# A change to a kernel

A Trainium2 kernel in raw Bass. Each change is traced through the code before it is run; then its result is given, and at the end why.

## The inputs

From the reference program:

~~~python
D_MODEL = 1024
BATCH = 1
SEQ = 256
DEPTH = 2
GRID_W = 64
CTX_LEN = 256
N_MIXERS = 2
N_A_LAYERS = (DEPTH + 1) // 2
N_B_LAYERS = DEPTH // 2
D_FF = 2816
N_MOD = 9
EPS = 1e-6
ROPE_BASE = 10000.0
Q_BLOCK = 128
NEG_INF = -1e30
A_HEADS = 8
A_HEAD_DIM = 64
A_V_DIM = 2 * A_HEAD_DIM
A_QKV_COLS = 3 * A_HEADS * A_V_DIM
A_WIDTH = A_HEADS * A_V_DIM
B_Q_HEADS = 16
B_KV_HEADS = 4
B_HEAD_DIM = 64
B_GROUP = B_Q_HEADS // B_KV_HEADS
B_QKV_COLS = (B_Q_HEADS + 2 * B_KV_HEADS) * B_HEAD_DIM
B_WIDTH = B_Q_HEADS * B_HEAD_DIM
WINDOW = 128
BAND_BLOCK = 128
DEPTH_2 = 1
N_HEADS_DIL = 6
N_HEADS_MOBA = 6
N_HEADS_MEM = 4
N_HEADS_MIX = N_HEADS_DIL + N_HEADS_MOBA + N_HEADS_MEM
HEAD_DIM = D_MODEL // N_HEADS_MIX
W_DIL = N_HEADS_DIL * HEAD_DIM
W_MOBA = N_HEADS_MOBA * HEAD_DIM
W_MEM = N_HEADS_MEM * HEAD_DIM
MIX_WIDTH = W_DIL + W_MOBA + W_MEM
IN_WIDTH = 3 * W_DIL + 3 * W_MOBA + W_MEM
DIL_CONFIGS = ((128, 1), (512, 4), (2048, 16))
MOBA_BLOCK = 256
MOBA_TOPK = 3
def setup_inputs(seed=0):
    out = dict(first_inputs(seed))
    for name, value in second_inputs(seed + 1).items():
        if name != "x":
            out[name + "_2"] = value
    return out
def setup_inputs(seed=0):
    import zlib
    import numpy as np
    out = dict(_drawn_inputs(seed))
    spreads = {}
    factors = {'a_q_gain': 2.822,
     'a_k_gain': 2.705,
     'b_q_gain': 7.103,
     'b_k_gain': 7.031,
     'b_sink': 8.0,
     'qg_dil_2': 5.651,
     'kg_dil_2': 5.344,
     'qg_moba_2': 5.583,
     'kg_moba_2': 5.316,
     'qg_mem_2': 4.609,
     'kg_mem_2': 4.853,
     'g_memtok_2': 3.481,
     'og_dil_2': 15.614,
     'og_moba_2': 15.169,
     'og_mem_2': 20.372,
     'g_ffn_2': 11.875}
    for name, (base, spread) in spreads.items():
        noise = np.random.default_rng([zlib.crc32(name.encode()), seed]).standard_normal(out[name].shape)
        drawn = base * np.exp(spread * noise) if base else spread * noise
        out[name] = jnp.asarray(drawn.astype(out[name].dtype))
    for name, factor in factors.items():
        out[name] = (out[name] * factor).astype(out[name].dtype)
    return out
~~~

## The kernel

This version passes the check below. Parts that the changes do not touch are left out, as marked.

~~~python
from contextlib import ExitStack
import concourse.bass as bass
from concourse import mybir
F32 = mybir.dt.float32
F32R = mybir.dt.float32r
U32 = mybir.dt.uint32
ACT = mybir.ActivationFunctionType
ALU = mybir.AluOpType
AX_X = mybir.AxisListType.X
P = 128
D = 1024
KC = D // P
NT = 256
HALVES = 2
FC = 22
WO_T = 3
R = 4
AHEAD = 3
HEAD = 64
EPS = 1e-6
NEG = -1.0e30
SCALE = HEAD ** -0.5
LAM_INIT = 0.2
N_MOD = 9
ADA_CHUNKS = N_MOD * KC
ADA_TILES = 4
STRIP = 32
ADA_PART = (14, 12, 10)
ADA_ORDER = (0, 2, 1, 3)
ADA_HOST = (("wi0", 10), ("pair_a", 2), ("wi1", 10), ("wi2", 10))
START_BATCHES = 2
BATCH = {host: START_BATCHES + n for n, (host, _) in enumerate(ADA_HOST)}
BATCH_MAX = 10
SIDE_ADDS = 4 * ADA_TILES
C_AT = 2 * (BATCH_MAX - 1)
EXPERT_CHUNKS = 128
TOPK = 16
# ... lines 38 to 44 stand in the diff
POOL_LOWS = (range(0, 13), range(17, 27))
UPDATES = (("LC", 1), ("LC", 2), ("LC", 1), ("LC", 1), ("L", 0), ("L", 0), ("L", 0))
SMALL = {}
_at = 0
for _name, _n in (("a_q", 1), ("a_k", 1), ("a_sub", 1), ("b_q", 1), ("b_k", 1), ("dil_q", 1), ("dil_k", 1),
                  ("moba_q", 1), ("moba_k", 1), ("mem_q", 1), ("mem_k", 1), ("g_mix", KC), ("g_mem", KC),
                  ("og", KC), ("g_ffn", KC), ("one", 1), ("pick", 2 * KC - 1), ("sink", 16), ("lam", 4 * HEAD), ("c", 2 * KC),
                  ("ada_b", 2 * ADA_CHUNKS)):
    SMALL[_name] = (_at, _n)
    _at += _n
N_SMALL = _at
def stream_plan():
    at, first = 0, {}
    for name, n in (("ada0", ADA_TILES * ADA_PART[0]), ("wi0", 2 * FC), ("wo0", KC * WO_T), ("qkv_a", 24),
                    ("ada1", ADA_TILES * ADA_PART[1]), ("out_a", KC),
                    ("wi1", 2 * FC), ("wo1", KC * WO_T), ("wi2", 2 * FC), ("wo2", KC * WO_T),
                    ("qkv_b", 12), ("ada2", ADA_TILES * ADA_PART[2]), ("out_b", KC), ("wi3", 2 * FC), ("wo3", KC * WO_T),
                    ("proj_c", 24), ("out_c", KC), ("peer_q", PEER_ROWS), ("peer", 2 * EXPERT_CHUNKS)):
        assert at % R == 0 and n % R == 0
        first[name] = at
        at += n
    return first, at
FIRST, N_TILES = stream_plan()
def hosted_groups():
    at, got = len(ADA_ORDER), {}
    for host, n in ADA_HOST:
        got[host] = range(at, at + n)
        at += n
    assert at == sum(ADA_PART)
    assert all(n <= BATCH_MAX for _, n in ADA_HOST)
    return got
HOSTED = hosted_groups()
def ring_plan():
    at, first = 0, {}
    for name, n in (("wi0", 2 * FC), ("wo0", KC * WO_T), ("qkv_a", 24),
                    ("pair_a", ADA_TILES * len(HOSTED["pair_a"])), ("out_a", KC),
                    ("wi1", 2 * FC), ("wo1", KC * WO_T), ("wi2", 2 * FC), ("wo2", KC * WO_T),
                    ("qkv_b", 12), ("out_b", KC), ("wi3", 2 * FC), ("wo3", KC * WO_T),
                    ("proj_c", 24), ("out_c", KC), ("peer_q", PEER_ROWS), ("peer", 2 * EXPERT_CHUNKS)):
        assert at % R == 0 and n % R == 0
        first[name] = at
        at += n
# ... lines 87 to 92 stand in the diff
    return t - max(0, min(t, ADA_TO) - ADA_FROM)
def ada_source(g):
    part = 0 if g < ADA_PART[0] else 1 if g < ADA_PART[0] + ADA_PART[1] else 2
    return FIRST[f"ada{part}"] + ADA_TILES * (g - sum(ADA_PART[:part]))
def program(nc, w_stream, x_in, mem_in, small_in, const_in, rope_in, fan_in, mask_in, bias_in, sub_in, gelu_dram, out):
    with ExitStack() as ctx:
        def sb(name, shape, at, dt=F32):
            return nc.alloc_sbuf_tensor_at(name, shape, dt, offset=at)
        def sem(name):
            return ctx.enter_context(nc.semaphore(name))
        KB = 1024
        base = 1152
        raw = sb("raw", [P, R, D], base)
        w_hi = sb("w_hi", [P, R, D], base + 16 * KB, F32R)
        w_lo = sb("w_lo", [P, R, D], base + 32 * KB, F32R)
        X = sb("X", [P, HALVES, KC, NT], base + 48 * KB)
        H = sb("H", [P, HALVES, 2, KC, NT], base + 64 * KB, F32R)
        x_squares = sb("x_squares", [P, KC, 2 * NT], base + 64 * KB)
        gates_at = base + 80 * KB
        arena = base + 96 * KB
        scratch = arena + 88 * KB
        act_hi = sb("act_hi", [P, FC, 2 * NT], arena, F32R)
        act_lo = sb("act_lo", [P, FC, 2 * NT], arena + 44 * KB, F32R)
        Q = sb("Q", [P, KC, 2 * NT], arena)
        K = sb("K", [P, KC, 2 * NT], arena + 16 * KB)
        V = sb("V", [P, 4, D], arena + 32 * KB)
        Qc = sb("Qc", [P, KC, NT], arena)
        Kc = sb("Kc", [P, KC, NT], arena + 8 * KB)
        Vc = sb("Vc", [P, 2, D], arena + 16 * KB)
        bias = sb("bias", [P, 12, 2, NT], arena + 24 * KB)
        pT = sb("pT", [P, 2, 2 * D], arena + 48 * KB)
# ... lines 124 to 128 left out
        S = sb("S", [P, 2, PEER_ROWS, P], arena + 8 * KB)
# ... lines 130 to 180 left out
        bank = [ctx.enter_context(nc.psum_tensor(f"bank{n}", [P, 512], F32)) for n in range(8)]
# ... lines 182 to 189 left out
        raw_loaded = [sem(f"raw_loaded{s}") for s in range(R)]
# ... lines 191 to 213 left out
        z_ready = sem("z_ready")
        y_ready = sem("y_ready")
# ... lines 216 to 230 left out
        def of(stage, name):
            key = f"{stage}_{name}"
            if key not in stage_sems:
                stage_sems[key] = sem(key)
            return stage_sems[key]
# ... lines 236 to 238 left out
        def h_ap(kind, c, halves):
            return H[:, :, kind, c, :] if halves == "LC" else H[:, "LC".index(halves), kind, c, :]
# ... lines 241 to 255 left out
        for name, halves, groups, src, (scale, shift), summed in (
# ... lines 257 to 261 left out
                ("post1", "L", whole, x_src("L"), modulated(1, 6, 7), True),
                ("mix_c", "L", whole, x_src("L"), gain("g_mix"), True),
                ("og_c", "L", [([0, 1, 2], 3 * P), ([3, 4, 5], 3 * P), ([6, 7], 2 * P)], lambda c: Qc[:, c, :],
                 gain("og"), False),
                ("ffn_c", "L", whole, x_src("L"), gain("g_ffn"), True)):
# ... lines 267 to 292 left out
        def sums_before(u):
            return sum(2 if late(n) else 1 for n in range(u))
        def half_cols(half):
            return slice(0, NT) if half == "L" else slice(NT, 2 * NT) if half == "C" else slice(0, 2 * NT)
        def squares_of(m):
            return stage_sq[:, 0, :] if m == 0 else stage_raw[:, m % 2, :]
        def late_bank(u, m, half):
            return bank[4 + m % 4] if half == "L" else bank[4 + m - (KC - late(u))]
        def sums_bank(half):
            return bank[3] if half == "C" else bank[0]
        def next_splits(stage, u, m):
            per = WO_T if stage[:2] == "wo" else 1
            tiles = [RING[stage] + per * m + k + AHEAD for k in range(per)]
            if not late(u) or m < KC - 1:
                return tiles, []
            now = 1 if per > 1 else 0
            return tiles[:now], tiles[now:]
        def late_count(u, m):
            return sum(late(n) for n in range(u)) + m - (KC - late(u)) + 1
        def norm_done(name):
            return NORMS[name]["chunk_at"] + (2 * KC if NORMS[name]["by_halves"] else KC)
        def tile_list(*parts):
            got = []
            for kind, n, halves, gain_name, roped, to in parts:
                got += [dict(kind=kind, halves=halves, gain=gain_name, rope=roped, to=to, c=c) for c in range(n)]
            y = z = r = 0
            for t in got:
                t["y"] = y = y + (t["kind"] == "n")
                t["z"] = z = z + (t["kind"] != "n" or t["rope"])
                t["r"] = r = r + (t["kind"] != "n")
            return got
# ... lines 324 to 336 stand in the diff
            "pair_a": dict(proj="qkv_a", units=[(p, q) for p in range(KC) for q in range(4)], per=4),
            "pair_b": dict(proj="qkv_b", units=[(p, q) for p in range(KC) for q in range(2)], per=2),
            "pair_c": dict(proj="proj_c", units=[(p, q) for p in range(KC) for q in range(2)], per=2),
        }
        LAG = 2
        EARLY_HEADS = range(0, KC - 1)
        LATE_HEADS = range(KC - 1, KC)
        units_a = PAIRS["pair_a"]["units"]
        ada_step = {4 * k // 3: k for k in range(2 * len(HOSTED["pair_a"]))}
        ada_end = max(ada_step)
        def turn_bank(u):
            return bank[4 if u % 2 == 0 else 7]
        def head_bank(c):
            return bank[c % 4]
        def values_due(u, late):
            return (u - LAG - late) // 4 - 1 if u > LAG + late and (u - LAG - late) % 4 == 0 else None
        def ada_group(pair, u):
            groups = HOSTED[pair]
            return groups[u // 2] if u < 2 * len(groups) else None
        def batch_after(pair, u, k):
            return pair in HOSTED and u - k == (ada_end if pair == "pair_a" else 2 * len(HOSTED[pair]) - 1)
        def after_ada(pair):
            return [RING["out_a"] + n for n in range(AHEAD)] if pair == "pair_a" else []
        def ada_half(u):
            return range(2 * (u % 2), 2 * (u % 2) + 2)
        def ada_first(g):
            return RING["pair_a"] + ADA_TILES * (g - HOSTED["pair_a"][0])
        STRIPS = {"wi0": bank[4], "pair_a": bank[5], "wi1": bank[4], "wi2": bank[4]}
        def batch_rows(host):
            return stage_sq[:, 0, :] if host[:2] == "wi" else ada_rows[:, :]
        def selector(n):
# ... lines 368 to 377 left out
        def wi_steps(engine, f, step, unrolled=False):
            n, last = hosts(f), FC // 2
# ... lines 380 to 383 left out
            elif n > 1:
# ... lines 385 to 390 left out
            if rest < last:
                with engine.Fori(rest, last) as i:
                    step(i, None, False)
        def value_bank(pair, p):
            return bank[6 + p % 2 if pair == "pair_c" else 6]
        def unit_keys(pair, q):
            if pair == "pair_a":
                return (0, 512) if q < 2 else (NT, 512)
            return (0, 512) if pair == "pair_b" else (0, NT)
        def proj_bank(k):
            return bank[(1, 6, 7)[k % 3]]
        block = ctx.enter_context(nc.Block())
        @block.sync
        def _(sp):
            for to, src in ((small[:, :], small_in), (consts[:, :, :], const_in)):
                sp.dma_start(to, src).then_inc(in_loaded, 16)
            stages = sorted(RING, key=RING.get)
            def source(stage):
                return ada_source(HOSTED[stage][0]) if stage in HOSTED and stage.startswith("pair") else FIRST[stage]
            def fetch(to, n):
                return sp.dma_start(to, w_stream[bass.ds(n, 1)].rearrange("o p n -> p (o n)"))
            def load_tile(stage, at, i=0):
                if isinstance(i, int):
                    at, i = at + R * i, 0
                t = RING[stage] + at
                s = t % R
                if not isinstance(i, int):
                    if is_ada(t):
                        sp.wait_ge(tile_used, t + 1 - R + R * i)
                    else:
                        sp.wait_ge(lo_ready, split_at(t) + 1 - R + R * i)
                elif t >= R:
                    if is_ada(t - R):
# ... lines 424 to 430 stand in the diff
                if isinstance(j, int) and j == 0 and half == 0:
                    sp.wait_ge(hl_ready, norm_done(("pre0", "post0", "pre1")[f]))
                if not (isinstance(j, int) and added + SIDE_ADDS * j == 0):
                    sp.wait_ge(side_added, added + SIDE_ADDS * j)
                for k in range(2):
                    fetch(ada_side[:, k, :], ada_source(groups[0]) + 2 * half + k + ADA_TILES * j
                          ).then_inc(side_loaded[k], 16)
            def load_wi(f, i, side):
                for s in range(R):
                    load_tile(f"wi{f}", s, i)
                    if side is not None and s % 2 == 1:
                        load_side(f, side, s // 2)
            sp.dma_start(X[:, :, :, :], x_in).then_inc(x_loaded, 16)
            for n, g in enumerate(ADA_ORDER):
                for k in range(ADA_TILES):
                    fetch(ada_start[:, ADA_TILES * n + k, :], ada_source(g) + k).then_inc(ada_in[n], 16)
                if n == 1:
                    for s in range(AHEAD):
                        load_tile("wi0", s)
            sp.wait_ge(ada_in[len(ADA_ORDER) - 1], 16 * ADA_TILES)
            load_tile("wi0", AHEAD)
            sp.dma_start(mem[:, :, :], mem_in).then_inc(mem_loaded, 16)
            for stage in stages:
                end = min([RING[other] for other in stages if RING[other] > RING[stage]] + [N_RING])
                n = (end - RING[stage]) // R
                f = int(stage[2:]) if stage[:2] == "wi" else None
                if f is not None:
                    side = hosts(f)
                    if f:
                        load_wi(f, 0, None)
                    rest = 1
                    if side:
                        load_wi(f, rest, 0)
                        with sp.Fori(1, side) as i:
                            load_wi(f, i + 1, i)
                        rest += side
                    if rest < n:
                        with sp.Fori(rest, n) as i:
                            load_wi(f, i, None)
# ... lines 470 to 476 stand in the diff
            for c in range(KC):
                sp.wait_ge(of("peer", "out_ready"), c + 1)
                sp.dma_start(out[:, c, :], X[:, 0, c, :]).then_inc(out_stored, 16)
            sp.wait_ge(out_stored, 16 * KC)
        @block.scalar
        def _(act):
            chain = [0]
            def link(ins):
                chain[0] += 1
                ins.then_inc(act_chain, 1)
                act.wait_ge(act_chain, chain[0])
            def split(t, i=0, per=0):
                if isinstance(i, int):
                    t, per = t + per * i, 0
                    if t >= N_RING or is_ada(t):
                        return
                s = t % R
                act.wait_ge(raw_loaded[s], 16 * (t // R + 1) + 16 * (per // R) * i)
                if t >= R or per:
                    act.wait_ge(tile_used, t - R + 1 + per * i)
                nc.scalar.activation(w_hi[:, s, :], raw[:, s, :], ACT.Copy).then_inc(hi_ready, 1)
            def batch_out(host):
                if host[:2] == "wi":
                    act.wait_ge(part_summed, groups_before(int(host[2:]) + 1))
                else:
                    act.wait_ge(tile_used, ada_first(HOSTED[host][-1]) + ADA_TILES)
                nc.scalar.activation(batch_rows(host), STRIPS[host][:, :], ACT.Copy).then_inc(rows_ready, 1)
            def start_out(b):
                act.wait_ge(ada_done, b + 1)
                nc.scalar.activation(start_rows[:, b, :], bank[4 + b][:, :], ACT.Copy).then_inc(rows_ready, 1)
# ... lines 507 to 511 left out
            def norm_by_halves(name, split_next, between):
# ... lines 513 to 518 left out
                def high(step):
                    half, c = step // KC, step % KC
                    act.wait_ge(z_ready, n["chunk_at"] + step + 1)
# ... lines 522 to 524 left out
                root("L")
# ... lines 526 to 538 left out
            def norm(name, before={}):
                n = NORMS[name]
                hv = n["halves"]
                def high(c):
                    if c in before:
                        before[c]()
                    act.wait_ge(z_ready, n["chunk_at"] + c + 1)
# ... lines 546 to 553 left out
                def root(g):
                    if g >= 2:
                        act.wait_ge(z_ready, n["chunk_at"] + n["groups"][g - 2][0][-1] + 1)
# ... lines 557 to 562 left out
                elif name == "pre0":
# ... lines 564 to 594 left out
            def rows_out(update, m, tiles):
# ... lines 596 to 599 left out
                squares(update, m, halves if m < KC - n else "L")
# ... lines 601 to 630 left out
            def project(stage):
                tiles = PROJ[stage]
                t0 = RING[stage]
                def root(k):
                    if tiles[k]["kind"] != "n":
# ... lines 636 to 638 left out
                    if y > 2:
                        act.wait_ge(of(stage, "y_ready"), y - 2)
                    root_of(stage_rs[:, y % 2, 0:w], bank[2 + y % 2][:, 0:w], tiny[:, 0:1]
                            ).then_inc(of(stage, "rs_ready"), 1)
                for k, t in enumerate(tiles):
# ... lines 644 to 646 left out
                    if k >= 2:
                        old = tiles[k - 2]
                        if old["kind"] == "n":
                            act.wait_ge(of(stage, "y_ready"), old["y"])
# ... lines 651 to 653 left out
                    ins.then_inc(of(stage, "evac_ready"), 1)
                    if t["kind"] == "n":
# ... lines 656 to 663 left out
            def attend_a():
# ... lines 665 to 684 left out
                def o_out(p):
# ... lines 686 to 690 left out
                    nc.scalar.activation(Q[:, p, :], value_bank("pair_a", p)[:, :], ACT.Copy
# ... lines 692 to 700 left out
                last = len(units_a)
                splits = after_ada("pair_a")
                for u in range(last + LAG + 1):
                    if batch_after("pair_a", u, 1):
                        batch_out("pair_a")
                    if LAG <= u < last + LAG:
                        copies(u - LAG)
                    if u < last:
                        exps(u)
                    if u == last:
                        split(splits[0])
                        root(0, EARLY_HEADS)
                    if u == last + 1:
# ... lines 714 to 773 left out
            def project_out(stage, halves, update):
# ... lines 775 to 780 left out
                for m in range(KC):
                    for t in next_splits(stage, update, m)[0]:
                        split(t)
                    if m:
                        squares(update, m - 1, "L")
                squares(update, KC - 1, "L")
# ... lines 787 to 816 left out
            project("qkv_a")
# ... lines 818 to 824 left out
            project("qkv_b")
            attend("pair_b")
            project_out("out_b", "L", 4)
            norm("post1")
            nc.scalar.activation(H[:, 1, 0, :, :], mem[:, :, :], ACT.Copy).then_inc(mem_split, 1)
            ffn(3, "L", 5)
# ... lines 831 to 834 left out
            project("proj_c")
            attend("pair_c")
            norm("og_c")
            project_out("out_c", "L", 6)
# ... lines 839 to 868 left out
            with act.Fori(0, (ROUTE_CHUNKS - EXP_CHUNKS) // R) as i:
# ... lines 870 to 879 left out
            def spread_step(i, q, first=False):
                k = R * i + q
                early(i, q, at=ROUTE_CHUNKS)
# ... lines 883 to 904 left out
            gelu_out(SPREAD_GROUPS // R - 1, R - 1, at=ROUTE_CHUNKS)
            for q in range(R):
                act.wait_ge(gelu_stored[q], 16 * (EARLY_CHUNKS // R))
            def early_v(i, q, last):
                if not (last and q == R - 1):
# ... lines 910 to 912 left out
                if not last:
# ... lines 914 to 945 left out
        def _(dve):
# ... lines 947 to 951 left out
            def split(t, i=0, per=0):
# ... lines 953 to 958 left out
                nc.vector.tensor_tensor(w_lo[:, s, :], raw[:, s, :], w_hi[:, s, :].bitcast(F32), ALU.subtract
# ... lines 960 to 977 left out
            def norm(name, after={}):
# ... lines 979 to 981 left out
                def low(c):
                    dve.wait_ge(hh_ready, n["chunk_at"] + c + 1)
                    y = z_buf(c)
                    if n["shift"] is not None:
                        dve.wait_ge(y_ready, n["shifted_at"] + c + 1)
# ... lines 987 to 989 left out
                for g, (chunks, _) in enumerate(n["groups"]):
                    rs = stage_rs[:, g % 2, :]
                    dve.wait_ge(rs_ready, n["group_at"] + g + 1)
                    for c in chunks:
# ... lines 994 to 1001 left out
                        ins.then_inc(z_ready, 1)
# ... lines 1003 to 1008 left out
            def norm_by_halves(name, split_next, rest_of_update):
# ... lines 1010 to 1012 left out
                def z(step):
# ... lines 1014 to 1016 left out
                    nc.vector.tensor_tensor(z_buf(c)[:, half_cols("LC"[half])], X[:, half, c, :], stage_rs[:, half, 0:NT],
                                            ALU.mult).then_inc(z_ready, 1)
                def low(step):
                    half, c = step // KC, step % KC
                    dve.wait_ge(hh_ready, n["chunk_at"] + step + 1)
                    dve.wait_ge(y_ready, n["shifted_at"] + step + 1)
                    nc.vector.tensor_tensor(H[:, half, 1, c, :], stage_y[:, c % 2, half_cols("LC"[half])],
                                            H[:, half, 0, c, :].bitcast(F32), ALU.subtract).then_inc(hl_ready, 1)
# ... lines 1025 to 1053 left out
            def late_rows(stage, u, half, gate, per):
                for m in range(KC - late(u), KC):
                    if half == "L":
# ... lines 1057 to 1061 left out
            def rows_out(stage, u, gate, per):
# ... lines 1063 to 1073 left out
                if n:
                    late_rows(stage, u, "L", gate, per)
# ... lines 1076 to 1138 left out
            def project(stage):
                tiles = PROJ[stage]
                t0 = RING[stage]
                def dest(t):
                    to, c, w = t["to"], t["c"], width(t["halves"])
                    if stage == "proj_c":
                        c += int(to[1])
                        return Qc[:, c, :] if to[0] == "Q" else Kc[:, c, :]
                    return (Q if to == "Q" else K)[:, c, 0:w]
                def scaled(k):
                    t = tiles[k]
                    if t["kind"] != "n":
# ... lines 1151 to 1155 left out
                    nc.vector.scalar_tensor_tensor(out=to, in0=stage_raw[:, k % 2, 0:w], scalar=sm(t["gain"]), in1=rs,
                                                   op0=ALU.mult, op1=ALU.mult).then_inc(of(stage, "y_ready"), 1)
                def second(k):
                    t = tiles[k]
                    w = width(t["halves"])
                    if t["kind"] == "n" and not t["rope"]:
                        return
                    y, z = t["y"], t["z"]
                    if t["kind"] != "n":
                        dve.wait_ge(of(stage, "rot_ready"), t["r"])
                    src = bank[4 + z % 2][:, 0:w]
                    if t["kind"] == "v":
                        c = t["c"] + (int(t["to"][1]) if stage == "proj_c" else 0)
                        to = (Vc if stage == "proj_c" else V)[:, 0:w // P, c * P:(c + 1) * P]
                        ins = nc.vector.tensor_copy(to, src.rearrange("p (k e) -> p k e", e=P))
                    elif t["kind"] == "s":
                        ins = nc.vector.tensor_copy(S[:, :, t["c"], :], src.rearrange("p (k e) -> p k e", e=P))
                    else:
                        if z > 1:
                            dve.wait_ge(of(stage, "z_ready"), z - 1)
                        dve.wait_ge(of(stage, "y_ready"), y)
# ... lines 1177 to 1179 left out
                        if t["to"] == "K2":
# ... lines 1181 to 1189 left out
                    ins.then_inc(of(stage, "z_ready"), 1)
# ... lines 1191 to 1200 left out
            def attend_a():
# ... lines 1202 to 1237 left out
                def scaled(c):
                    dve.wait_ge(of("pair_a", "o_ready"), c + 1)
                    o = Q[:, c, :].rearrange("p (q e) -> p q e", q=4)
# ... lines 1241 to 1244 left out
                    nc.vector.scalar_tensor_tensor(out=h_ap(1, c, "LC"), in0=cols(head_bank(c), "LC"), scalar=sm("a_sub"),
                                                   in1=h_ap(0, c, "LC").bitcast(F32), op0=ALU.mult, op1=ALU.subtract
                                                   ).then_inc(of("pair_a", "ol_ready"), 1)
# ... lines 1248 to 1250 left out
                last = len(units_a)
                splits = after_ada("pair_a")
                for u in range(last + 1):
                    if batch_after("pair_a", u, 3):
                        batch_store("pair_a")
                    if u < last:
# ... lines 1257 to 1367 left out
            def first_norm():
                n = NORMS["pre0"]
                rs = stage_rs[:, 0, :]
                def z(c):
                    if c >= 4:
                        dve.wait_ge(hl_ready, c - 3)
                    nc.vector.tensor_tensor(cols(z_buf(c), "LC"), X[:, :, c, :], cols(rs, "LC"), ALU.mult).then_inc(z_ready, 1)
                def shifted(c):
# ... lines 1376 to 1379 left out
                    ins.then_inc(y_ready, 1)
                def low(c):
                    dve.wait_ge(y_ready, c + 1)
                    dve.wait_ge(hh_ready, c + 1)
                    nc.vector.tensor_tensor(h_ap(1, c, "LC"), cols(stage_y[:, c % 2, :], "LC"), h_ap(0, c, "LC").bitcast(F32),
                                            ALU.subtract).then_inc(hl_ready, 1)
# ... lines 1386 to 1422 left out
            project("qkv_a")
# ... lines 1424 to 1437 left out
            project("qkv_b")
            attend("pair_b")
            project_out("out_b", 1, "L", 4)
# ... lines 1441 to 1444 left out
            ffn(3, 1, 8, "L", 5)
            norm("mix_c")
            project("proj_c")
# ... lines 1448 to 1450 left out
            project_out("out_c", None, "L", 6)
# ... lines 1452 to 1463 left out
            own_lows = [n for n in range(ROUTE_CHUNKS) if not any(n in steps for steps in POOL_LOWS)]
# ... lines 1465 to 1469 left out
            dve.wait_ge(of("peer_q", "z_ready"), PEER_ROWS)
# ... lines 1471 to 1528 left out
            dve.wait_ge(lo_ready, split_at(RING["peer"] + ROUTE_CHUNKS + AHEAD))
            def onehots(i, q, first):
# ... lines 1531 to 1542 left out
                split(RING["peer"] + ROUTE_CHUNKS + q + AHEAD, i, R)
# ... lines 1544 to 1563 left out
            def early_v(i, last):
                for q in range(R):
                    if not (last and q + 1 >= R):
                        weight_low(R * i + q + 1, (q + 1) % 2)
                    if not (last and q + 2 >= R):
# ... lines 1569 to 1598 left out
        def _(pool):
            def norm_by_halves(name):
                n = NORMS[name]
                for step in range(2 * KC):
                    half, c = step // KC, step % KC
                    cut = half_cols("LC"[half])
                    pool.wait_ge(z_ready, n["chunk_at"] + step + 1)
                    if step >= 2:
                        pool.wait_ge(hl_ready, n["chunk_at"] + step - 1)
                    nc.gpsimd.tensor_scalar(stage_y[:, c % 2, cut], z_buf(c)[:, cut], n["scale"](c, half),
                                            n["shift"](c, half), ALU.mult, ALU.add).then_inc(y_ready, 1)
            def norm(name):
                n = NORMS[name]
                for c in range(KC):
                    pool.wait_ge(z_ready, n["chunk_at"] + c + 1)
# ... lines 1614 to 1620 left out
                    ins.then_inc(y_ready, 1)
            def project(stage):
                for t in PROJ[stage]:
# ... lines 1624 to 1626 left out
                    pool.wait_ge(of(stage, "y_ready"), y)
                    if t["z"] > 1:
                        pool.wait_ge(of(stage, "z_ready"), t["z"] - 1)
                    nc.gpsimd.tensor_tensor(stage_z[:, 1, 0:w], stage_y[:, y % 2, 0:w], rope[:, 0, 0:w], ALU.mult
                                            ).then_inc(of(stage, "cos_ready"), 1)
            def low_parts(steps):
                for n in steps:
# ... lines 1634 to 1637 left out
                    nc.gpsimd.tensor_tensor(w_lo[:, t % R, :], raw[:, t % R, :], w_hi[:, t % R, :].bitcast(F32),
                                            ALU.subtract).then_inc(lo_ready, 1)
            for name in ("mix_a", "qkv_a", "post0", "pre1", "mix_b", "qkv_b", "post1"):
                if name == "qkv_a":
                    pool.wait_ge(table_loaded, 16)
                if name == "qkv_b":
                    pool.wait_ge(table_loaded, 48)
                if name in PROJ:
                    project(name)
                elif NORMS[name]["by_halves"]:
# ... lines 1648 to 1650 left out
            pool.wait_ge(of("peer_q", "z_ready"), PEER_ROWS)
# ... lines 1652 to 1656 left out
        def _(pe):
            def passes(to, s, block_at, hi, lo, first, last):
# ... lines 1659 to 1661 left out
                return nc.tensor.matmul(to, w_lo[:, s, cut], hi, start=False, stop=last, skip_group_check=True)
# ... lines 1663 to 1701 left out
            def ada_product(pair, g, tiles):
                row = g - HOSTED[pair][0]
                for n in tiles:
                    t = ada_first(g) + n
                    pe.wait_ge(raw_loaded[t % R], 16 * (t // R + 1))
                for n in tiles:
                    strips(STRIPS[pair], n, raw[:, (ada_first(g) + n) % R, :], row, row == 0).then_inc(tile_used, 1)
# ... lines 1709 to 1767 left out
            def ffn(f, name, halves, update):
# ... lines 1769 to 1795 left out
                def row(m, half, sums_at=None):
# ... lines 1797 to 1799 left out
                    for kk in range(WO_T):
# ... lines 1801 to 1803 left out
                        for k in range(min(KC, FC - KC * kk)):
                            j = KC * kk + k
                            ins = passes(to[:, cut], t % R, k, act_hi[:, j, cut], act_lo[:, j, cut], j == 0, j == FC - 1)
                            if j == sums_at:
                                x_sums(update, "L")
                        if whole_row or half == "C":
                            ins.then_inc(tile_used, 1)
                    if not whole_row and half == "L":
                        ins.then_inc(half_done, 1)
                rows(update, row)
            def rows(update, row):
# ... lines 1815 to 1819 left out
                for half in "LC" if n else ():
                    for m in range(KC - n, KC):
                        pe.wait_ge(x_done, piece_count(update, m - 4 if half == "L" else 4 + m - (KC - n)))
# ... lines 1823 to 1825 left out
            def project(stage, name=None):
                tiles = PROJ[stage]
# ... lines 1828 to 1830 left out
                def tile_product(k):
                    if k >= 3:
                        pe.wait_ge(of(stage, "evac_ready"), k - 2)
                        if tiles[k - 3]["kind"] == "n":
                            pe.wait_ge(of(stage, "sq_ready"), tiles[k - 3]["y"])
                    if stage == "proj_c" and k == 4:
# ... lines 1837 to 1840 left out
                for k in range(len(tiles) + 2):
                    if (AHEAD if name else 1) <= k + 1 < len(tiles):
                        tile_product(k + 1)
                    if 1 <= k <= len(tiles) and tiles[k - 1]["kind"] == "n":
                        y, w = tiles[k - 1]["y"], width(tiles[k - 1]["halves"])
                        pe.wait_ge(of(stage, "sq_ready"), y)
                        if y > 2:
                            pe.wait_ge(of(stage, "rs_ready"), y - 2)
                        nc.tensor.matmul(bank[2 + y % 2][:, 0:w], ones_head, stage_sq[:, y % 2, 0:w], start=True,
                                         stop=True).then_inc(of(stage, "ss_ready"), 1)
                    if k < 2:
                        continue
                    t = tiles[k - 2]
                    if t["kind"] == "n":
                        continue
                    z, w = t["z"], width(t["halves"])
                    if z > 2:
                        pe.wait_ge(of(stage, "z_ready"), z - 2)
                    to = bank[4 + z % 2]
                    if t["kind"] == "v":
                        pe.wait_ge(of(stage, "evac_ready"), k - 1)
                        for b in range(w // P):
                            ins = nc.tensor.transpose(to[:, b * P:(b + 1) * P],
                                                      stage_raw[:, (k - 2) % 2, b * P:(b + 1) * P], ident)
                    else:
                        pe.wait_ge(of(stage, "evac_ready"), k - 1)
                        if z == 1:
                            pe.wait_ge(table_loaded, 80)
                        for b in range(2):
                            ins = nc.tensor.matmul(to[:, b * P:(b + 1) * P],
                                                   stage_raw[:, (k - 2) % 2, b * P:(b + 1) * P], sub[:, t["c"], :],
# ... lines 1872 to 1880 stand in the diff
                    if u >= 2:
                        pe.wait_ge(of("pair_a", "p_ready"), u - 1)
                    for c in range(2):
                        rows = slice(HEAD * c, HEAD * (c + 1))
                        ins = nc.tensor.matmul(bank[2 * (u % 2) + c][:, 0:hi - lo], Q[rows, p, q * P:(q + 1) * P],
                                               K[rows, p, lo:hi], start=True, stop=True)
                    ins.then_inc(of("pair_a", "s_ready"), 1)
# ... lines 1888 to 1893 stand in the diff
                    for b in range((hi - lo) // P):
                        ins = nc.tensor.transpose(turn_bank(u)[:, b * P:(b + 1) * P], probs[:, u % 3, 0, b * P:(b + 1) * P],
                                                  ident)
                    ins.then_inc(of("pair_a", "tr_ready"), 1)
                def values(p):
                    pe.wait_ge(of("pair_a", "pT_ready"), 4 * (p + 1))
                    if p >= 1:
                        pe.wait_ge(of("pair_a", "o_ready"), p)
                    t = pT[:, p % 2, :].rearrange("p (k q) -> p k q", k=4)
                    for q in range(4):
                        cut = slice(q * P, (q + 1) * P)
                        first = unit_keys("pair_a", q)[0] // P
                        for k in range(first, 4):
                            ins = nc.tensor.matmul(value_bank("pair_a", p)[:, cut], t[:, k, cut], V[:, k, p * P:(p + 1) * P],
                                                   start=k == first, stop=k == 3)
                    ins.then_inc(of("pair_a", "pv_ready"), 1)
                last = len(units_a)
                for u in range(last + LAG + 1):
                    if u < last:
                        scores(u)
                    p = values_due(u, 0)
                    if p is not None:
                        values(p)
                    if LAG <= u < last + LAG:
                        transposes(u - LAG)
                    if batch_after("pair_a", u, 2):
                        batch_turn("pair_a")
                    if u in ada_step:
                        k = ada_step[u]
                        ada_product("pair_a", HOSTED["pair_a"][k // 2], ada_half(k))
            def turn_heads(heads):
                for c in heads:
                    pe.wait_ge(of("pair_a", "o_scaled"), c + 1)
                    if c >= 4:
                        pe.wait_ge(of("pair_a", "ol_ready"), c - 3)
                    for q in range(4):
                        cut = slice(q * P, (q + 1) * P)
                        ins = nc.tensor.transpose(head_bank(c)[:, cut], Q[:, c, cut], ident)
                    ins.then_inc(of("pair_a", "o_turned"), 1)
            def first_heads(targets, t0):
                turn_heads(range(4))
                for k in range(KC):
                    pe.wait_ge(of("pair_a", "ol_ready"), k + 1)
                    for n, to in enumerate(targets):
                        if k == 0:
                            pe.wait_ge(lo_ready, split_at(t0 + n) + 1)
                        ins = passes(to[:, :], (t0 + n) % R, k, h_ap(0, k, "LC"), h_ap(1, k, "LC"), k == 0, k == KC - 1)
                        if k == KC - 1:
                            ins.then_inc(tile_used, 1)
                    if k + 4 < KC:
                        turn_heads(range(k + 4, k + 5))
            def attend(pair):
# ... lines 1946 to 1954 stand in the diff
                    lo, hi = unit_keys(pair, q)
                    if u >= 2:
                        pe.wait_ge(of(pair, "max_ready"), u - 1)
                    for c in range(2):
                        rows = slice(HEAD * c, HEAD * (c + 1))
                        keys = {"pair_b": K, "pair_c": Kc}[pair][rows, p // 2 if pair == "pair_b" else p,
                                                                              lo:hi]
                        ins = nc.tensor.matmul(bank[2 * (u % 2) + c][:, 0:hi - lo], q_of[rows, p, q * P:(q + 1) * P], keys,
                                               start=True, stop=True)
                    ins.then_inc(of(pair, "s_ready"), 1)
# ... lines 1965 to 1970 stand in the diff
                    for c in range(2):
                        for b in range((hi - lo) // P):
                            ins = nc.tensor.transpose(bank[4 + c][:, b * P:(b + 1) * P],
                                                      probs[:, u % 3, c, b * P:(b + 1) * P], ident)
                    ins.then_inc(of(pair, "tr_ready"), 1)
                def values(p):
                    pe.wait_ge(of(pair, "pT_ready"), per * (p + 1))
                    if pair == "pair_b":
                        if p >= 1:
                            pe.wait_ge(of(pair, "ol_ready"), p)
                    elif p >= 2:
                        pe.wait_ge(of(pair, "o_ready"), p - 1)
                    to = value_bank(pair, p)
                    nk = 4 if pair == "pair_b" else 2
                    for k in range(nk):
                        for c in range(2):
                            t = pT[:, p % 2, c * D:c * D + nk * NT].rearrange("p (k q) -> p k q", k=nk)
                            at = (p // 2) * HEAD if pair == "pair_b" else (2 * p + c) * HEAD
                            v = (V if pair == "pair_b" else Vc)[:, k, at:at + HEAD]
                            ins = nc.tensor.matmul(to[HEAD * c:HEAD * (c + 1), 0:NT], v, t[:, k, :], start=k == 0,
                                                   stop=k == nk - 1)
                    ins.then_inc(of(pair, "pv_ready"), 1)
                for u in range(len(units) + LAG + 1):
                    if u < len(units):
                        scores(u)
                    if u > LAG and (u - LAG) % per == 0:
                        values((u - LAG) // per - 1)
                    if LAG <= u < len(units) + LAG:
                        transposes(u - LAG)
                    if batch_after(pair, u, 2):
# ... lines 2001 to 2004 left out
            def project_out(stage, halves, update, name=None):
# ... lines 2006 to 2008 left out
                elif name:
                    first_products(name, bank[4:4 + AHEAD], t0, halves)
                def row(m, half, sums_at=None):
# ... lines 2012 to 2018 left out
                    for k in range(KC):
                        ins = passes(late_bank(update, m, half)[:, half_cols(half)], (t0 + m) % R, k, h_ap(0, k, half),
                                     h_ap(1, k, half), k == 0, k == KC - 1)
                        if k == sums_at:
                            x_sums(update, "L")
                    ins.then_inc(half_done if half == "L" else tile_used, 1)
# ... lines 2025 to 2037 left out
            project("qkv_a", "mix_a")
# ... lines 2039 to 2042 left out
            project("qkv_b", "mix_b")
            attend("pair_b")
            pe.wait_ge(of("pair_b", "ol_ready"), KC)
            project_out("out_b", "L", 4)
            ffn(3, "post1", "L", 5)
            pe.wait_ge(mem_split, 3)
            project("proj_c")
            attend("pair_c")
            sums("og_c")
            project_out("out_c", "L", 6, "og_c")
# ... lines 2053 to 2055 left out
            pe.wait_ge(of("peer_q", "z_ready"), PEER_ROWS)
            def early_up(i, q, first=False, at=0):
                if not (first and q < 2):
                    pe.wait_ge(of("peer", "gelu"), at + R * i + q - 1)
                product(bank[4 + q % 2], t0 + at + q, "L", i, R)
            for q in range(R):
                early_up(0, q, True)
            with pe.Fori(1, ROUTE_CHUNKS // R) as i:
# ... lines 2064 to 2082 left out
            for q in range(R):
                early_up(0, q, at=ROUTE_CHUNKS)
                spread(0, q, True)
            with pe.Fori(1, SPREAD_GROUPS // R - 1) as i:
                for q in range(R):
                    early_up(i, q, at=ROUTE_CHUNKS)
                    spread(i, q, False)
            for q in range(R - 1):
                early_up(SPREAD_GROUPS // R - 1, q, at=ROUTE_CHUNKS)
                spread(SPREAD_GROUPS // R - 1, q, False)
            spread(SPREAD_GROUPS // R - 1, R - 1, False)
            early_up(SPREAD_GROUPS // R - 1, R - 1, at=ROUTE_CHUNKS)
            pe.wait_ge(of("peer", "ident_kept"), 1)
            pe.wait_ge(of("peer", "gates"), SPREAD_GROUPS)
            def up(t, b, i=0, per=0):
                product(bank[4 + b], t, "L", i, per)
# ... lines 2099 to 2131 left out
def kernel(**inputs):
# ... lines 2133 to 2175 left out
    small = dict(
        a_q=twice("a_q_gain"), a_k=twice("a_k_gain"), a_sub=col(a["a_subln_gain"]), b_q=twice("b_q_gain"),
        b_k=twice("b_k_gain"), dil_q=twice("qg_dil_2"), dil_k=twice("kg_dil_2"), moba_q=twice("qg_moba_2"),
        moba_k=twice("kg_moba_2"), mem_q=twice("qg_mem_2"), mem_k=twice("kg_mem_2"), g_mix=col(a["g_mix_2"]),
# ... lines 2180 to 2217 left out
    for name in arrays:
        arrays[name] = np.ascontiguousarray(arrays[name], dtype=f32)
        args[name] = nc.dram_tensor(f"{name}_dram", arrays[name].shape, F32, kind="ExternalInput").ap()
    args["gelu_dram"] = nc.dram_tensor("gelu_scratch", (EARLY_CHUNKS, P, NT), F32, kind="Internal").ap()
    args["out"] = nc.dram_tensor("out_dram", (P, KC, NT), F32, kind="ExternalOutput").ap()
# ... lines 2223 to 2226 left out
~~~

## The check

Each version is built for the chip and then run in the instruction-level simulator with its race detector on. The run must end, and the outputs must be finite and agree with the reference within bounds. A version can fail by a data race, a semaphore race, a deadlock, NaN or inf, wrong values, a read of memory that it has not written, or a refusal by the build. The simulator fills memory that was never written with NaN and refuses most reads of bytes that still belong to an earlier tile. The race detector takes semaphore waits and drains, with what follows from them, as order. Queue order serves between TensorE's matmuls and transposes, except in the row-tile case below; on another engine it does not order a compute instruction's write after an earlier compute instruction's read, whatever the distance. It also counts as data races, when nothing orders them, two engines on one PSUM bank and 32-partition quadrant, reads included; two matmuls from different row tiles of one tiling mode into one bank and quadrant; and two Pool instructions in which different Q7 cores both read or both write the same 16 partitions, the cores being counted from each operand's start partition. A wait on an engine's compute instruction covers its earlier compute instructions. Most reads of SBUF or PSUM bytes last written under another tensor's name are refused, padding included.

## Change 1, to the kernel above

~~~diff
--- before.py
+++ after.py
@@ -38,7 +38,7 @@
 HALF_TURN = [(p + 16) % 32 for p in range(32)]
 PEER_ROWS = 16
 TOKENS_PER_GROUP = 4
-ROUTE_CHUNKS = 44
+ROUTE_CHUNKS = 48
 EXP_CHUNKS = 32
 SPREAD_GROUPS = 256 // TOKENS_PER_GROUP
 EARLY_CHUNKS = ROUTE_CHUNKS + SPREAD_GROUPS
@@ -87,6 +87,8 @@
     return first, at
 RING, N_RING = ring_plan()
 ADA_FROM, ADA_TO = RING["pair_a"], RING["pair_a"] + ADA_TILES * len(HOSTED["pair_a"])
+TILE_ORDER = {"qkv_b": (0, 1, *range(4, 12), 2, 3),
+              "proj_c": (*range(0, 10), *range(13, 19), 22, 23, *range(10, 13), *range(19, 22))}
 def is_ada(t):
     return ADA_FROM <= t < ADA_TO
 def split_at(t):
@@ -324,13 +326,13 @@
         PROJ = {
             "qkv_a": tile_list(("n", 8, "LC", "a_q", True, "Q"), ("n", 8, "LC", "a_k", True, "K"),
                                ("v", 8, "LC", None, False, "V")),
-            "qkv_b": tile_list(("n", 2, "LC", "b_k", True, "K2"), ("v", 2, "LC", None, False, "V"),
-                               ("n", 8, "L", "b_q", True, "Q")),
+            "qkv_b": tile_list(("n", 2, "LC", "b_k", True, "K2"), ("n", 8, "L", "b_q", True, "Q"),
+                               ("v", 2, "LC", None, False, "V")),
             "proj_c": tile_list(("n", 2, "C", "mem_k", False, "K6"), ("v", 2, "C", None, False, "V6"),
                                 ("n", 3, "L", "dil_q", False, "Q0"), ("n", 3, "L", "dil_k", False, "K0"),
-                                ("v", 3, "L", None, False, "V0"), ("n", 3, "L", "moba_q", False, "Q3"),
-                                ("n", 3, "L", "moba_k", False, "K3"), ("v", 3, "L", None, False, "V3"),
-                                ("n", 2, "L", "mem_q", False, "Q6")),
+                                ("n", 3, "L", "moba_q", False, "Q3"), ("n", 3, "L", "moba_k", False, "K3"),
+                                ("n", 2, "L", "mem_q", False, "Q6"), ("v", 3, "L", None, False, "V0"),
+                                ("v", 3, "L", None, False, "V3")),
             "peer_q": tile_list(("s", PEER_ROWS, "L", None, False, "S")),
         }
         PAIRS = {
@@ -424,7 +426,8 @@
                         sp.wait_ge(tile_used, t + 1 - R)
                     else:
                         sp.wait_ge(lo_ready, split_at(t - R) + 1)
-                fetch(raw[:, s, :], source(stage) + at + R * i).then_inc(raw_loaded[s], 16)
+                n = TILE_ORDER[stage][at] if stage in TILE_ORDER else at + R * i
+                fetch(raw[:, s, :], source(stage) + n).then_inc(raw_loaded[s], 16)
             def load_side(f, j, half):
                 groups = HOSTED[f"wi{f}"]
                 added = SIDE_ADDS * groups_before(f) + SIDE_ADDS // 2 * half
@@ -470,7 +473,10 @@
                 else:
                     for s in range(R):
                         load_tile(stage, s)
-                    if n > 1:
+                    if stage in TILE_ORDER:
+                        for at in range(R, R * n):
+                            load_tile(stage, at)
+                    elif n > 1:
                         with sp.Fori(1, n) as i:
                             for s in range(R):
                                 load_tile(stage, s, i)
@@ -1872,9 +1878,8 @@
                                                    start=True, stop=True)
                     ins.then_inc(of(stage, "rot_ready"), 1)
             def attend_a():
-                last = PROJ["qkv_a"][-1]
-                pe.wait_ge(of("qkv_a", "y_ready"), last["y"])
-                pe.wait_ge(of("qkv_a", "z_ready"), last["z"])
+                pe.wait_ge(of("qkv_a", "evac_ready"), len(PROJ["qkv_a"]))
+                pe.wait_ge(of("qkv_a", "z_ready"), max(t["z"] for t in PROJ["qkv_a"] if t["kind"] == "n"))
                 def scores(u):
                     p, q = units_a[u]
                     lo, hi = unit_keys("pair_a", q)
@@ -1888,6 +1893,8 @@
                 def transposes(u):
                     p, q = units_a[u]
                     lo, hi = unit_keys("pair_a", q)
+                    if u == 0:
+                        pe.wait_ge(of("qkv_a", "z_ready"), PROJ["qkv_a"][-1]["z"])
                     pe.wait_ge(of("pair_a", "w_ready"), u + 1)
                     if u >= 2:
                         pe.wait_ge(of("pair_a", "pT_ready"), u - 1)
@@ -1946,9 +1953,10 @@
                 plan = PAIRS[pair]
                 units, per, stage = plan["units"], plan["per"], plan["proj"]
                 last = PROJ[stage][-1]
-                if last["y"]:
-                    pe.wait_ge(of(stage, "y_ready"), last["y"])
-                pe.wait_ge(of(stage, "z_ready"), last["z"])
+                pe.wait_ge(of(stage, "evac_ready"), len(PROJ[stage]))
+                pe.wait_ge(of(stage, "y_ready"), last["y"])
+                if stage == "qkv_b":
+                    pe.wait_ge(of(stage, "z_ready"), max(t["z"] for t in PROJ[stage] if t["kind"] == "n"))
                 q_of = Qc if pair == "pair_c" else Q
                 def scores(u):
                     p, q = units[u]
@@ -1965,6 +1973,8 @@
                 def transposes(u):
                     p, q = units[u]
                     lo, hi = unit_keys(pair, q)
+                    if u == 0:
+                        pe.wait_ge(of(stage, "z_ready"), last["z"])
                     pe.wait_ge(of(pair, "w_ready"), u + 1)
                     if u >= 1:
                         pe.wait_ge(of(pair, "pT_ready"), u)
~~~

### Trace

1. The diff, hunk by hunk.
 - `ROUTE_CHUNKS` 44 to 48: moves `EARLY_CHUNKS`, the peer loop bounds, the `gelu_scratch` shape and the `gelu_stored` wait.
 - `TILE_ORDER`: new table of source tiles for `qkv_b` and `proj_c`.
 - `PROJ`: V tiles of `qkv_b` move to the end, and V0 and V3 of `proj_c` to the end; touches y, z, r counts, banks 1, 6, 7, 2+y%2, 4+z%2.
 - `load_tile`: the DRAM index comes from `TILE_ORDER`; slot `s` and its semaphore are unchanged.
 - SP stage loop: the two stages are unrolled.
 - `attend_a` on PE: start waits become `evac_ready` 24 and `z_ready` of the last n tile; the full `z_ready` wait moves into `transposes(0)`.
 - `attend` on PE: the same for pair b, with `y_ready` kept; pair c too, but without a `z_ready` wait at the start.

2. Chunk counts. `EARLY_CHUNKS` goes from 44+64=108 to 48+64=112, below 128, and 112/4=28 is whole. `(48-32)//4`=4 trips against 3 before. `ROUTE_CHUNKS // R`=12. The `gelu_stored[q]` wait becomes 16*28. The DRAM scratch is sized by `EARLY_CHUNKS`. `POOL_LOWS` ends at 26, and `own_lows` is derived from `range(ROUTE_CHUNKS)`, so steps 44 to 47 fall to DVE. The last split before the spread is awaited at `RING["peer"] + ROUTE_CHUNKS + AHEAD`, also derived. Parts of these loops are left out; the printed bounds agree with one another.

3. `TILE_ORDER`. Does it match `PROJ`? Old `qkv_b`: K 0-1, V 2-3, Q 4-11. The new list is K, Q, V, and the tuple gives 0, 1, 4..11, 2, 3: 12 entries, matching. Old `proj_c`: K6 0-1, V6 2-3, Q0 4-6, K0 7-9, V0 10-12, Q3 13-15, K3 16-18, V3 19-21, Q6 22-23. The new list needs 0..9, 13..18, 22, 23, 10..12, 19..21. The tuple is that, with 10+6+2+3+3=24 entries. Closed.

4. Unrolled loads. `load_tile(stage, at)` with i=0 keeps `at`. For `qkv_b`, n=3: at 0..3, then 4..11. `t = RING[stage] + at`, `s = t % R`, and each waits `lo_ready, split_at(t - R) + 1` before reusing the slot. The semaphore is `raw_loaded[s]` in ring order, so the counts in `split` (`16 * (t // R + 1)`) hold. No symbolic `i` reaches `TILE_ORDER[stage][at]`, because the Fori branch is now an `elif`. Closed.

5. The `project` pipeline under the new order. In `qkv_b`, y is 1..10, z is 1..10 for the n tiles and 11, 12 for V, r is 1, 2. PE product k=10 uses `bank[(1,6,7)[1]]`=6 after `evac_ready` 8 and, since tile 7 is n, `sq_ready` 8. V transpose z=11 goes to bank 5 after `z_ready` 9, z=12 to bank 4 after `z_ready` 10. DVE waits `rot_ready` 1, then 2. Pool skips V tiles. In `proj_c`, V6 has z=1,2 and the last six V tiles z=3..8; y ends at 16. The `k == 4` condition still meets the first "L" tile. The n-to-v transition already occurs in `qkv_a`. No cycle is seen.

6. `attend` start, `pair_b` and `pair_c`. Scores write banks 0..3. Bank 1 is a projection bank: `evac_ready` of all tiles covers the evacuation, but are the squares for n tiles also done? Squares feed the sums, the sums feed `rs_ready`, and `y_ready` last follows them. Banks 2 and 3 are read by the root, whose `rs_ready` DVE awaits before `y_ready`. For `pair_b` the roped Q and K need `z_ready` 10, which is awaited. For `pair_c`, Qc and Kc are written by the `y_ready` instruction. Banks 4 and 5 are first rewritten in `transposes(0)`, which now waits `z_ready` last. `values` come later, so V is covered. `HOSTED` holds no `pair_b` or `pair_c`, so nothing else of PE writes banks 4 or 5 there. Closed on the printed lines.

7. `attend_a` start. `PROJ["qkv_a"]` has 24 tiles: z is 1..16 for Q and K, 17..24 for V. The new waits are `evac_ready` 24 and `z_ready` 16. The V tiles use `to = bank[4 + z % 2]`: z=23 is bank 5, z=24 is bank 4. DVE reads them with `tensor_copy(to, src...)` in `second`, then increments `z_ready`. Inside `project`, the transposes for z=24 wait only `z_ready` 22. So on entry to `attend_a` PE knows `z_ready` 22, and the copies of z=23 from bank 5 and z=24 from bank 4 may be pending. Q and K are complete at 16, and banks 0..3 are free by the same reasoning as in step 6.

8. Does anything in the PE loop touch bank 4 or 5 before `transposes(0)`? `transposes(0)` runs at u=2, since `LAG <= u`. The loop body at u=0 is `scores(0)`; `values_due(0, 0)` is None; no transposes; then `if u in ada_step`. `ada_step = {4 * k // 3: k ...}` gives key 0 for k=0 and key 1 for k=1. So at u=0 `ada_product("pair_a", HOSTED["pair_a"][0], ada_half(0))` runs with tiles 0 and 1, and at u=1 with tiles 2 and 3. It calls `strips(STRIPS[pair], n, raw[...], row, row == 0)`, and `STRIPS["pair_a"]` is `bank[5]`. That is the bank DVE copies for z=23.

9. Is that write ordered after the DVE copy by some other route?
 - `ada_product` waits `raw_loaded[t % R]`. The load of ring tile `RING["pair_a"]` waits `lo_ready, split_at(t - R) + 1`, that is `qkv_a` tile 20; the next waits for tile 21. The low parts of those tiles had to exist before products 20 and 21, well before the transpose of tile 22 that DVE copies. They do not imply `z_ready` 23.
 - `scores(0)` and `scores(1)` have no wait, because `if u >= 2` guards `p_ready`.
 - `evac_ready` 24 comes from ACT. Evacuating tile 23 needs its product and the release of `stage_raw` by tile 21; nothing printed makes ACT wait for the copy of tile 22.
 The body of `strips` is left out, but it takes a bank, a tile number, an operand and a row, and its caller carries the waits. Before the change, `pe.wait_ge(of("qkv_a", "z_ready"), last["z"])` with value 24 preceded this call and supplied the order.

10. Do the accesses truly conflict? The copy reads all 128 partitions and 512 columns of bank 5. The strips write `STRIP = 32` partition quadrants of that bank, with `row == 0` as the start. The Trainium skill's PSUM page says that TensorE writing and VectorE reading one bank and quadrant together is a collision, whatever the columns. Queue order on PE does not involve DVE. The strip can also overwrite V values before they are copied; the missing order itself exists on every schedule.

11. Remaining place: `transposes(0)` of `pair_a` writes `turn_bank(0)`=bank 4 after `z_ready` 24, and `values(0)` reads V afterwards. Both close, but they come after the u=0 and u=1 strips.

12. Weighing. The reorder, loads and counts hold. The certain fault is the bank 5 strip write in `attend_a` at u=0, with PE knowing only `z_ready` 22 while DVE's z=23 copy reads bank 5. The forecast is a data race reported there. The remaining doubt is the unprinted body of `strips`.

Verdict before the run: it fails with a data race (chance of passing: 9 in 100).

### Result

The version failed with a data race.

~~~text
PsumBankConflict: PSUM bank conflict (core 0): PE WRITE(bank5) and the earlier DVE READ(bank5) both use PSUM bank 5, partitions 0-31, and nothing orders them: the earlier instruction is DVE instruction #495 and engine PE is only synchronized with DVE instructions through #494.
Prior Instruction I-5003 : DVE TensorCopy wait:S[qkv_a_rot_ready]>=7 out=[dt.float32@V_59_set+768:[[4096, 128], [1024, 4], [1, 128]]] in=[dt.float32@bank5_set:[[512, 128], [1, 512]]]  update:S[qkv_a_z_ready]++1
Current Instruction I-11304 :  PE Matmult wait:S[raw_loaded1]>=384 out=[dt.float32@bank5_set:[[512, 32], [1, 512]]] in=[dt.float32@raw_49_set:[[4096, 128], [1, 512]], dt.float32@cs_100_set+18:[[400, 128], [1, 32]]] start_tensor_calc=True stop_tensor_calc=False tile_size=(128, 32) tile_position=(0, 0) 
~~~

## Trying a fix

Steps 7 to 9 found this fault. DVE instruction #495, with `V_59_set+768` and `qkv_a_rot_ready` 7, is the z=23 copy from bank 5. PE, synchronized through #494, knows only `z_ready` 22. The repair must supply 23 before the first strip.

~~~diff
--- before.py
+++ after.py
@@ -1928,4 +1928,6 @@
                     if u in ada_step:
                         k = ada_step[u]
+                        if k == 0:
+                            pe.wait_ge(of("qkv_a", "z_ready"), PROJ["qkv_a"][-1]["z"] - 1)
                         ada_product("pair_a", HOSTED["pair_a"][k // 2], ada_half(k))
             def turn_heads(heads):
~~~

The count is 24 - 1 = 23, so the z=23 copy completes before any strip writes bank 5. `scores(0)` still goes first, and `transposes(0)` still waits for 24 before bank 4. The copy needs only a transpose that PE issued earlier, so no cycle appears. Pairs b and c host no strips. The remaining risk is a second fault behind the first, in left-out buffer layouts or the peer loops with 48 chunks. Chance of passing: 84 in 100.

The patched version passed the check.

The run confirms that a wait for 23 before the first strip removes the conflict, and that nothing else fails in the simulator; the patched version was not run on a chip. The patch cures the fault with just the order needed: `scores(0)` still precedes the wait, and the wait for 24 stays in `transposes(0)`. Given up is only the freedom of the first strips and the later PE work to overlap the z=23 copy.

## Why change 1 failed

The deciding rule is in the Trainium skill's PSUM page: a TensorE write and a VectorE read of one bank and quadrant must be ordered. Before the change, the entry wait for `last["z"]` = 24 gave that order to the strips as well as to the scores. A chip would be harmed if they overlap: the page gives error 1004 and wrong reads. A strip could also overwrite V values that are not yet copied.

The trace in hindsight. The forecast was right, and by the real cause. Step 8 decided it, on the ground laid by steps 7 and 9.

The result settles the doubt left by the unprinted body of `strips`: the matmul shown carries only a `raw_loaded1` wait and writes bank 5. Step 2 rested partly on left-out peer loops, and step 6 partly on left-out lines. The patched version keeps the new order, the 48 chunks and the split waits of all three pairs, so all of these passed in the simulator.

To carry over. When an entry wait is moved down to the first use of one set of banks, list every other instruction of that engine issued in between, hosted side work included, and check the banks and buffers it touches against the accesses that the old wait covered.
